# Staging layout of the mixing and output-projection weights, and earlier prefetch of the first expert's weight slabs

A Trainium2 kernel in raw Bass, reviewed for correctness before it was run.

## The reference

~~~python
import jax, jax.numpy as jnp
from jax import lax
import numpy as np
D_MODEL = 1024
BATCH = 1
SEQ = 512
DEPTH = 1
HEAD_DIM = 64
NSA_HEADS = 8
NSA_KV_GROUPS = 2
FOX_HEADS = 8
ROT_DIM = HEAD_DIM // 4
ROPE_THETA = 500000.0
CMP_BLOCK = 32
CMP_STRIDE = 16
SEL_BLOCK = 64
N_SEL = 8
WINDOW = 512
Q_BLOCK = 128
N_EXPERTS = 32
TOP_K = 4
D_FF = D_MODEL
SWIGLU_ALPHA = 1.702
SWIGLU_LIMIT = 7.0
MOE_BLOCK = 128
NORM_EPS = 1e-6
NEG = -1e30
FORCE_BONUS = 1e4
NSA_Q = NSA_HEADS * HEAD_DIM
NSA_KV = NSA_KV_GROUPS * HEAD_DIM
NSA_GATE = NSA_HEADS * 3
FOX_W = FOX_HEADS * HEAD_DIM
IN_SIZES = [NSA_Q, NSA_KV, NSA_KV, NSA_KV, NSA_KV, NSA_KV, NSA_KV, NSA_GATE, FOX_W, FOX_W, FOX_W, FOX_HEADS, D_MODEL, D_MODEL]
IN_COLS = sum(IN_SIZES)
IN_SPLITS = [int(v) for v in np.cumsum(IN_SIZES)[:-1]]
kernel_name = 'hybrid_nsa_fox_moe_block'
def rms_norm(x, g):
    xf = x.astype(jnp.float32)
    y = xf * lax.rsqrt(jnp.mean(xf * xf, axis=-1, keepdims=True) + NORM_EPS)
    return (y * g.astype(jnp.float32)).astype(x.dtype)
def masked_softmax(logits, mask):
    l = jnp.where(mask, logits.astype(jnp.float32), NEG)
    return jnp.where(mask, jax.nn.softmax(l, axis=-1), 0.0)
def partial_rope(x, positions):
    freqs = ROPE_THETA ** (-jnp.arange(0, ROT_DIM, 2, dtype=jnp.float32) / ROT_DIM)
    ang = positions.astype(jnp.float32)[..., None] * freqs
    cos, sin = jnp.cos(ang)[:, :, None, :], jnp.sin(ang)[:, :, None, :]
    xr = x[..., :ROT_DIM].astype(jnp.float32)
    x1, x2 = xr[..., :ROT_DIM // 2], xr[..., ROT_DIM // 2:]
    rot = jnp.concatenate([x1 * cos - x2 * sin, x2 * cos + x1 * sin], axis=-1)
    return jnp.concatenate([rot.astype(x.dtype), x[..., ROT_DIM:]], axis=-1)
def compress_blocks(kv, pos_emb, w1, w2):
    B, S, G, DH = kv.shape
    n_c = (S - CMP_BLOCK) // CMP_STRIDE + 1
    idx = np.arange(n_c)[:, None] * CMP_STRIDE + np.arange(CMP_BLOCK)[None, :]
    blk = kv[:, idx] + pos_emb[None, None, :, None, :]
    blk = jnp.moveaxis(blk, 3, 2).reshape(B, n_c, G, CMP_BLOCK * DH)
    return jax.nn.gelu(blk @ w1) @ w2
def nsa_mixer(q, k_c, v_c, k_s, v_s, k_w, v_w, gate_logits, positions, cmp_pos_emb, cmp_w1, cmp_w2):
    B, S = q.shape[:2]
    G, HPG, DH = NSA_KV_GROUPS, NSA_HEADS // NSA_KV_GROUPS, HEAD_DIM
    scale = DH ** -0.5
    n_q = S // Q_BLOCK
    q = q.reshape(B, S, NSA_HEADS, DH)
    k_c, v_c, k_s, v_s, k_w, v_w = [a.reshape(B, S, G, DH) for a in (k_c, v_c, k_s, v_s, k_w, v_w)]
    t = jnp.arange(S)
    kcmp = compress_blocks(k_c, cmp_pos_emb[0], cmp_w1[0], cmp_w2[0])
    vcmp = compress_blocks(v_c, cmp_pos_emb[1], cmp_w1[1], cmp_w2[1])
    n_c = kcmp.shape[1]
    cmp_end = jnp.arange(n_c) * CMP_STRIDE + CMP_BLOCK - 1
    cmp_mask = cmp_end[None, :] <= t[:, None]
    qg = q.reshape(B, S, G, HPG, DH)
    logits = jnp.einsum('bsghd,bcgd->bghsc', qg, kcmp) * scale
    p_cmp = masked_softmax(logits, cmp_mask)
    o_c = jnp.einsum('bghsc,bcgd->bsghd', p_cmp.astype(vcmp.dtype), vcmp).reshape(B, S, NSA_HEADS, DH)
    n_sb = S // SEL_BLOCK
    n_sel = min(N_SEL, n_sb)
    ci = np.arange(n_c)[:, None] * CMP_STRIDE
    sj = np.arange(n_sb)[None, :] * SEL_BLOCK
    overlap = jnp.asarray(((ci < sj + SEL_BLOCK) & (ci + CMP_BLOCK > sj)).astype(np.float32))
    imp = jnp.einsum('bghsc,cj->bgsj', p_cmp, overlap)
    blk_id = jnp.arange(n_sb)[None, :]
    cur = (t // SEL_BLOCK)[:, None]
    valid = blk_id * SEL_BLOCK <= t[:, None]
    forced = (blk_id == 0) | (blk_id == cur) | (blk_id == cur - 1)
    score = jnp.where(forced, imp + FORCE_BONUS, jnp.where(valid, imp, NEG))
    _, sel_idx = lax.top_k(score, n_sel)
    q_r = partial_rope(q, positions).reshape(B, S, G, HPG, DH)
    k_s = partial_rope(k_s, positions)
    k_w = partial_rope(k_w, positions)
    q_blk = jnp.moveaxis(q_r.reshape(B, n_q, Q_BLOCK, G, HPG, DH), 1, 0)
    ks_blk = k_s.reshape(B, n_sb, SEL_BLOCK, G, DH).transpose(0, 3, 1, 2, 4)
    vs_blk = v_s.reshape(B, n_sb, SEL_BLOCK, G, DH).transpose(0, 3, 1, 2, 4)
    idx_blk = jnp.moveaxis(sel_idx.reshape(B, G, n_q, Q_BLOCK, n_sel), 2, 0)
    bi = jnp.arange(B)[:, None, None, None]
    gi = jnp.arange(G)[None, :, None, None]
    def sel_step(args):
        qb, ib, i = args
        tq = i * Q_BLOCK + jnp.arange(Q_BLOCK)
        kg = ks_blk[bi, gi, ib]
        vg = vs_blk[bi, gi, ib]
        lg = jnp.einsum('bqghd,bgqnkd->bgqhnk', qb, kg) * scale
        kpos = ib[..., None] * SEL_BLOCK + jnp.arange(SEL_BLOCK)
        mask = (kpos <= tq[:, None, None])[:, :, :, None].reshape(B, G, Q_BLOCK, 1, n_sel * SEL_BLOCK)
        p = masked_softmax(lg.reshape(B, G, Q_BLOCK, HPG, n_sel * SEL_BLOCK), mask)
        p = p.reshape(B, G, Q_BLOCK, HPG, n_sel, SEL_BLOCK).astype(vg.dtype)
        return jnp.einsum('bgqhnk,bgqnkd->bqghd', p, vg)
    o_s = lax.map(sel_step, (q_blk, idx_blk, jnp.arange(n_q)))
    o_s = jnp.moveaxis(o_s, 0, 1).reshape(B, S, NSA_HEADS, DH)
    kw_pad = jnp.pad(k_w, ((0, 0), (WINDOW, 0), (0, 0), (0, 0)))
    vw_pad = jnp.pad(v_w, ((0, 0), (WINDOW, 0), (0, 0), (0, 0)))
    def win_step(args):
        qb, i = args
        start = i * Q_BLOCK
        kb = lax.dynamic_slice_in_dim(kw_pad, start, WINDOW + Q_BLOCK, axis=1)
        vb = lax.dynamic_slice_in_dim(vw_pad, start, WINDOW + Q_BLOCK, axis=1)
        kpos = start - WINDOW + jnp.arange(WINDOW + Q_BLOCK)
        tq = start + jnp.arange(Q_BLOCK)
        mask = (kpos[None, :] <= tq[:, None]) & (kpos[None, :] > tq[:, None] - WINDOW) & (kpos[None, :] >= 0)
        lg = jnp.einsum('bqghd,bkgd->bgqhk', qb, kb) * scale
        p = masked_softmax(lg, mask[:, None, :]).astype(vb.dtype)
        return jnp.einsum('bgqhk,bkgd->bqghd', p, vb)
    o_w = lax.map(win_step, (q_blk, jnp.arange(n_q)))
    o_w = jnp.moveaxis(o_w, 0, 1).reshape(B, S, NSA_HEADS, DH)
    g = jax.nn.sigmoid(gate_logits.reshape(B, S, NSA_HEADS, 3)).astype(q.dtype)
    o = g[..., 0:1] * o_c + g[..., 1:2] * o_s + g[..., 2:3] * o_w
    return o.reshape(B, S, NSA_HEADS * DH)
def fox_mixer(q, k, v, f_logit, f_bias):
    B, S = q.shape[:2]
    H, DH = FOX_HEADS, HEAD_DIM
    scale = DH ** -0.5
    n_q = S // Q_BLOCK
    q, k, v = [a.reshape(B, S, H, DH) for a in (q, k, v)]
    log_f = jax.nn.log_sigmoid(f_logit.astype(jnp.float32) + f_bias.astype(jnp.float32))
    c = lax.cumsum(log_f, axis=1).transpose(0, 2, 1)
    q_blk = jnp.moveaxis(q.reshape(B, n_q, Q_BLOCK, H, DH), 1, 0)
    c_blk = jnp.moveaxis(c.reshape(B, H, n_q, Q_BLOCK), 2, 0)
    kpos = jnp.arange(S)
    def step(args):
        qb, cq, i = args
        tq = i * Q_BLOCK + jnp.arange(Q_BLOCK)
        lg = jnp.einsum('bqhd,bshd->bhqs', qb, k).astype(jnp.float32) * scale + (cq[..., None] - c[:, :, None, :])
        p = masked_softmax(lg, kpos[None, :] <= tq[:, None]).astype(v.dtype)
        return jnp.einsum('bhqs,bshd->bqhd', p, v)
    o = lax.map(step, (q_blk, c_blk, jnp.arange(n_q)))
    return jnp.moveaxis(o, 0, 1).reshape(B, S, H * DH)
def moe(h, router_w, router_b, w1, b1, w2, b2):
    B, S, D = h.shape
    T = B * S
    xt = h.reshape(T, D)
    logits = (xt @ router_w + router_b).astype(jnp.float32)
    top_v, top_i = lax.top_k(logits, TOP_K)
    gate = jax.nn.softmax(top_v, axis=-1)
    A = T * TOP_K
    flat_e = top_i.reshape(A)
    flat_tok = jnp.repeat(jnp.arange(T, dtype=jnp.int32), TOP_K)
    flat_w = gate.reshape(A)
    order = jnp.argsort(flat_e, stable=True)
    se, stok, sw = flat_e[order], flat_tok[order], flat_w[order]
    counts = jnp.zeros((N_EXPERTS,), jnp.int32).at[flat_e].add(1)
    padded = (counts + MOE_BLOCK - 1) // MOE_BLOCK * MOE_BLOCK
    start = jnp.cumsum(counts) - counts
    pend = jnp.cumsum(padded)
    pstart = pend - padded
    dest = pstart[se] + jnp.arange(A, dtype=jnp.int32) - start[se]
    nb = -(-A // MOE_BLOCK) + N_EXPERTS
    buf_tok = jnp.full((nb * MOE_BLOCK,), T, jnp.int32).at[dest].set(stok)
    buf_w = jnp.zeros((nb * MOE_BLOCK,), jnp.float32).at[dest].set(sw)
    blk_e = jnp.minimum(jnp.searchsorted(pend, jnp.arange(nb, dtype=jnp.int32) * MOE_BLOCK, side='right'), N_EXPERTS - 1)
    xin = jnp.concatenate([xt, jnp.zeros((1, D), xt.dtype)], axis=0)[buf_tok].reshape(nb, MOE_BLOCK, D)
    def expert_block(args):
        xb, e = args
        hc = xb @ w1[e] + b1[e]
        gt = jnp.minimum(hc[:, :D_FF], SWIGLU_LIMIT)
        up = jnp.clip(hc[:, D_FF:], -SWIGLU_LIMIT, SWIGLU_LIMIT)
        glu = gt * jax.nn.sigmoid(SWIGLU_ALPHA * gt)
        return ((up + 1.0) * glu) @ w2[e] + b2[e]
    y = lax.map(expert_block, (xin, blk_e)).reshape(nb * MOE_BLOCK, D)
    y = y * buf_w[:, None].astype(y.dtype)
    out = jnp.zeros((T + 1, D), y.dtype).at[buf_tok].add(y)[:T]
    return out.reshape(B, S, D)
def setup_inputs(seed: int = 0) -> dict:
    key = jax.random.key(seed)
    ks = jax.random.split(key, 20)
    L, D, E, F = DEPTH, D_MODEL, N_EXPERTS, D_FF
    nrm = lambda k, shape: jax.random.normal(k, shape, jnp.float32)
    return {
        'x': nrm(ks[0], (BATCH, SEQ, D)),
        'positions': jax.random.randint(ks[1], (BATCH, 1), 0, 1024, jnp.int32) + jnp.arange(SEQ, dtype=jnp.int32)[None, :],
        'norm1_g': 1.0 + 0.02 * nrm(ks[2], (L, D)),
        'w_in': nrm(ks[3], (L, D, IN_COLS)) * D ** -0.5,
        'cmp_pos_emb': 0.1 * nrm(ks[4], (L, 2, CMP_BLOCK, HEAD_DIM)),
        'cmp_w1': nrm(ks[5], (L, 2, CMP_BLOCK * HEAD_DIM, HEAD_DIM)) * (CMP_BLOCK * HEAD_DIM) ** -0.5,
        'cmp_w2': nrm(ks[6], (L, 2, HEAD_DIM, HEAD_DIM)) * HEAD_DIM ** -0.5,
        'fox_f_bias': 2.0 + 0.5 * nrm(ks[7], (L, FOX_HEADS)),
        'w_proj_nsa': nrm(ks[8], (L, NSA_Q, D)) * NSA_Q ** -0.5,
        'w_proj_fox': nrm(ks[9], (L, FOX_W, D)) * FOX_W ** -0.5,
        'w_out': nrm(ks[10], (L, D, D)) * D ** -0.5,
        'norm2_g': 1.0 + 0.02 * nrm(ks[11], (L, D)),
        'router_w': nrm(ks[12], (L, D, E)) * D ** -0.5,
        'router_b': 0.01 * nrm(ks[13], (L, E)),
        'expert_w1': nrm(ks[14], (L, E, D, 2 * F)) * D ** -0.5,
        'expert_b1': 0.01 * nrm(ks[15], (L, E, 2 * F)),
        'expert_w2': nrm(ks[16], (L, E, F, D)) * F ** -0.5,
        'expert_b2': 0.01 * nrm(ks[17], (L, E, D)),
        'norm_f_g': 1.0 + 0.02 * nrm(ks[18], (D,)),
    }
def reference(x, positions, norm1_g, w_in, cmp_pos_emb, cmp_w1, cmp_w2, fox_f_bias, w_proj_nsa, w_proj_fox, w_out, norm2_g, router_w, router_b, expert_w1, expert_b1, expert_w2, expert_b2, norm_f_g):
    for l in range(DEPTH):
        h = rms_norm(x, norm1_g[l])
        (nq, nkc, nvc, nks, nvs, nkw, nvw, ngate, fq, fk, fv, ff, gate_nsa, gate_fox) = jnp.split(h @ w_in[l], IN_SPLITS, axis=-1)
        o_nsa = nsa_mixer(nq, nkc, nvc, nks, nvs, nkw, nvw, ngate, positions, cmp_pos_emb[l], cmp_w1[l], cmp_w2[l])
        o_fox = fox_mixer(fq, fk, fv, ff, fox_f_bias[l])
        mixed = jax.nn.sigmoid(gate_nsa) * (o_nsa @ w_proj_nsa[l]) + jax.nn.sigmoid(gate_fox) * (o_fox @ w_proj_fox[l])
        x = x + mixed @ w_out[l]
        x = x + moe(rms_norm(x, norm2_g[l]), router_w[l], router_b[l], expert_w1[l], expert_b1[l], expert_w2[l], expert_b2[l])
    return rms_norm(x, norm_f_g)
_drawn_inputs = setup_inputs
def setup_inputs(seed=0):
    import zlib
    import numpy as np
    out = dict(_drawn_inputs(seed))
    spreads = {}
    factors = {'expert_b1': 8.0, 'expert_b2': 8.0, 'norm_f_g': 2.908}
    for name, (base, spread) in spreads.items():
        noise = np.random.default_rng([zlib.crc32(name.encode()), seed]).standard_normal(out[name].shape)
        drawn = base * np.exp(spread * noise) if base else spread * noise
        out[name] = __import__('jax').numpy.asarray(drawn.astype(out[name].dtype))
    for name, factor in factors.items():
        out[name] = (out[name] * factor).astype(out[name].dtype)
    return out
~~~

## The kernel before

This version passed the check below.

Parts that the change does not touch are left out, as marked.

~~~python
from contextlib import ExitStack
import numpy as np
import concourse.bass as bass
from concourse import mybir
F32 = mybir.dt.float32
BF16 = mybir.dt.bfloat16
F16 = mybir.dt.float16
I32 = mybir.dt.int32
ALU = mybir.AluOpType
ACT = mybir.ActivationFunctionType
AX = mybir.AxisListType
P = 128
S = 512
D = 1024
NT = S // P
NK = D // P
DH = 64
NH = 8
G = 2
HPG = NH // G
CB, CS = 32, 16
NC = (S - CB) // CS + 1
ROT = DH // 4
E = 32
TOPK = 4
F = D
TG = 32
NG = 3
CAP = NG * TG
MAX_EXTRA = (TOPK * S - 1) // (CAP + 1)
NX = 24
EPS = 1e-6
UNPLACED = 1024.0
PIECE = 2048.0
HOT_PARTS = ((0, 4), (4, 16), (16, E))
NEG = -1e30
SCALE = DH ** -0.5
ALPHA, LIMIT = 1.702, 7.0
SIZES = [NH * DH] + [G * DH] * 6 + [NH * 3] + [NH * DH] * 3 + [NH, D, D]
(C_Q, C_KC, C_VC, C_KS, C_VS, C_KW, C_VW, C_GATE, C_FQ, C_FK, C_FV, C_FF, C_GN, C_GF) = [
    int(v) for v in np.cumsum([0] + SIZES[:-1])]
N_SMALL = C_FQ - C_KC + NH
N_VW = P + NH * 3 + NH
NCP = 32
P_OFF = {3: 0, 2: 512, 0: 896, 1: 1024}
P_LEN = 1280
PT_OFF = {0: 0, 1: 4, 3: 7, 2: 8}
PT_FILLS = [[(0, 0), (0, 1), (0, 2), (0, 3)], [(1, 1), (1, 2), (1, 3), (3, 3)], [(2, 2), (2, 3)]]
SCORE_ORDER = [(1, 1), (0, 3), (1, 3), (0, 0), (0, 2), (1, 0), (1, 2), (0, 1)]
MAGIC = 1.5 * 2.0 ** 23
TWO_PI = 2 * np.pi
# ... lines 52 to 66 left out
PAIRS = NH // 2
PRE = (["hT%d" % c for c in range(NK)] + ["kc", "vc", "ks", "kw", "vs", "vw0", "vw1", "gn0", "gf0", "swks", "swkw",
       "ffT", "gn1", "gf1", "hkv", "cq", "gn2", "gf2", "kcmp", "vcmp", "q", "gn3", "gf3", "swq"])
BANKS = 8
SHARED, O_BANK, W0, W1 = 2, 5, 6, 7
NSA_BODY = [("cmp", W1), ("q", W0), ("gn", W1), ("pc", W0), ("swq", W0), ("gf", W0)]
NSA_LAST = [("cmp", W1), ("fq", W0), ("fk", W1), ("pc", W0), ("fv", W0)]
FOX_BODY = [("fq", W0), ("fk", W1), ("fv", W0)]
FOX_LAST = [("gn", W0), ("gf", W1)]
GATES_PRE = NK - PAIRS
class Fills:
    def __init__(self, start, names, i=0):
        self.bank = dict(names)
        self.at = {}
        self.per = {W0: 0, W1: 0}
        for n, b in names:
            self.at[n] = start[b] + self.per[b]
            self.per[b] += 1
        self.i = i
    def __call__(self, name):
        b = self.bank[name]
        return b, self.at[name] + self.i * self.per[b]
class PreFills:
    def __call__(self, name):
# ... lines 91 to 94 left out
N_NSA = {b: sum(n % BANKS == b for n in range(len(PRE))) for b in (W0, W1)}
N_NSA_LAST = later(N_NSA, NSA_BODY, PAIRS - 1)
N_FOX = later(N_NSA_LAST, NSA_LAST, 1)
N_FOX_LAST = later(N_FOX, FOX_BODY, PAIRS - 1)
N_WORK = later(N_FOX_LAST, FOX_LAST, 1)
DVE_NSA = 27
DVE_FOX = 9
def hybrid_block(nc, x, positions, norm1_g, w_in, cmp_pos_emb, cmp_w1, cmp_w2, fox_f_bias, w_proj_nsa,
                 w_proj_fox, w_out, norm2_g, router_w, router_b, expert_w1, expert_b1, expert_w2,
                 expert_b2, norm_f_g, rope_freqs, out):
    with ExitStack() as ctx:
        def sb(name, shape, dt=F32):
            return ctx.enter_context(nc.sbuf_tensor(name, shape, dt))
        def sem(name):
            return ctx.enter_context(nc.semaphore(name))
        x_v = x[0].rearrange("(t p) d -> p t d", p=P)
        w_in_v = w_in[0].rearrange("(c p) n -> p c n", p=P)
        w_out_v = w_out[0].rearrange("(c p) n -> p c n", p=P)
        out_v = out[0].rearrange("(t p) d -> p t d", p=P)
        decay_d = nc.dram_tensor("decay", (2, NH, S), F32, kind="Internal").ap()
        ring = sb("ring", [P, 12, 2048])
        stage = ring[:, 6:12, :].rearrange("p a b -> p (a b)")
        ring_f = ring[:, 0:6, :].rearrange("p a b -> p (a b)")
        w_gate = [[ring_f[:, 1024 * (2 * b + n):1024 * (2 * b + n + 1)].rearrange("p (c n) -> p c n", c=NK)
                   for n in range(2)] for b in range(2)]
        gate_raw = ring_f[:, 4096:4096 + NK * 2 * S].rearrange("p (c n s) -> p c n s", c=NK, n=2)
        def staged(at, *dims):
            n = int(np.prod(dims))
            v = stage[:, at:at + n]
            return v.rearrange("p (a b) -> p a b", a=dims[0]) if len(dims) == 2 else v.rearrange(
                "p (a b c) -> p a b c", a=dims[0], b=dims[1])
        w_small = staged(0, NK, N_SMALL)
        o1 = NK * N_SMALL
        w_q = staged(o1, NK, P)
        o2 = o1 + NK * P
        w_c1 = staged(o2, 2, 16, DH)
        w_c2 = staged(o2 + 2 * 16 * DH, 2, DH)
        pos_c = staged(o2 + 2 * 16 * DH + 2 * DH, 2, 16)
        w_fox = staged(0, 3, NK, P)
        xs = sb("xs", [P, NT, D])
        hT = sb("hT", [P, NK, S])
# ... lines 136 to 178 left out
        mx, ngm, sums, wts = (st[:, 16 + 8 * k:24 + 8 * k].rearrange("p (a b) -> p a b", a=2) for k in range(4))
        cmx, csum = (st[:, 48 + 8 * k:56 + 8 * k].rearrange("p (t h) -> p t h", t=NT) for k in range(2))
        lf = sb("lf", [P, 3, NT, NH])
        ones8, decay = oT_fox[0:NH, 0, :], oT_fox[0:NH, 1:3, :]
        pos_i = oT_fox[:, 3, :].bitcast(I32)
        c_query = lf[:, 1, :, :]
        hid = pcT[:, 0:3 * G * NC].rearrange("p (m g c) -> p m g c", m=3, g=G)
        hbias = sb("hbias", [P, 1])
        freq = sb("freq", [P, 1])
        ang = oT_nsa[:, :, :]
        ps = ctx.enter_context(nc.psum_tensor("ps", [P, 8, 512], F32))
        o_bank = ps[:, O_BANK, :]
        def work(b):
            return ps[:, b, :]
        def scores(h, t):
            bank, at = {3: (3 * h, 0), 2: (3 * h + 1, 0), 0: (3 * h + 1, 384), 1: (SHARED, 2 * P * h)}[t]
            return ps[:, bank, at:at + P * (t + 1)]
        def turned_at(h, k):
            return ps[:, SHARED, 2 * P * h:2 * P * (h + 1)] if k == 2 else ps[:, 3 * h + k, :]
        rows_loaded = [sem("rows_loaded%d" % t) for t in range(NT)]
        small_loaded = sem("small_loaded")
        pos_loaded = sem("pos_loaded")
        w_kv_loaded = sem("w_kv_loaded")
        w_small_loaded = sem("w_small_loaded")
        w_cmp_loaded = sem("w_cmp_loaded")
        w_q_loaded = sem("w_q_loaded")
        w_gate_loaded = [sem("w_gate_loaded%d" % b) for b in range(2)]
        w_fqk_loaded = sem("w_fqk_loaded")
        w_fv_loaded = sem("w_fv_loaded")
        decay_stored = sem("decay_stored")
        decay_rows = sem("decay_rows")
        consts = sem("consts")
        act_step = sem("act_step")
        dve_step = sem("dve_step")
        pool_step = sem("pool_step")
        pe_took, pool_took, dve_took = sem("pe_took"), sem("pool_took"), sem("dve_took")
        squares = sem("squares")
        root = sem("root")
        power = sem("power")
        mean_sq = sem("mean_sq")
        x_normed = sem("x_normed")
        work_full = [sem("work_full%d" % b) for b in range(BANKS)]
        work_free = [sem("work_free%d" % b) for b in range(BANKS)]
        angles = sem("angles")
        sines = sem("sines")
        raw_k_ready = sem("raw_k_ready")
        pool_rope = sem("pool_rope")
        rope_done = sem("rope_done")
        arg_ready = sem("arg_ready")
        func_ready = sem("func_ready")
        lf_ready = sem("lf_ready")
        decay_ready = sem("decay_ready")
        hid_ready = sem("hid_ready")
        cmp_ready = sem("cmp_ready")
        q_ready = sem("q_ready")
        scores_ready = sem("scores_ready")
        normed_lo = sem("normed_lo")
        max_ready = sem("max_ready")
        probs_ready = sem("probs_ready")
        turned_ready = sem("turned_ready")
        weights_ready = sem("weights_ready")
        normed = sem("normed")
        pT_ready = sem("pT_ready")
        pT_free = sem("pT_free")
        cmp_shifted = sem("cmp_shifted")
        cmp_exp = sem("cmp_exp")
        cmp_weighted = sem("cmp_weighted")
        cmp_masked = sem("cmp_masked")
        pT_hi_ready = sem("pT_hi_ready")
        decay_of_ready = sem("decay_of_ready")
        o_free = sem("o_free")
        fox_qk_ready = sem("fox_qk_ready")
        fox_v_ready = sem("fox_v_ready")
        table_d = nc.dram_tensor("table", (S + 1, D), F32, kind="Internal").ap()
        x2_d = nc.dram_tensor("x2", (S + 1 + CAP, D), F32, kind="Internal").ap()
        w_mix = [{"pn": staged(3072 * (b + 1) + 2048, PAIRS, P), "pf": staged(3072 * (b + 1) + 2560, PAIRS, P)}
                 for b in range(2)]
        w_o = [stage[:, at:at + D] for at in (9728, 10752, 3072, 4096, 6144, 7168, 0, 1024)]
        hT_f = hT[:, :, :].rearrange("p a s -> p (a s)")
        b_raw = ring_f[0:E, 0:2 * F]
        b_mid = ring_f[0:E, 2 * F:3 * F].bitcast(BF16)
        b_down = [rope_cos, rope_sin]
        gates_T = pcT[:, 0:P]
        qk_f = qk[:, :, :].rearrange("p a s -> p (a s)")
        gate_sig = [qk[:, 2 * b:2 * b + 2, :] for b in range(2)]
        bias = pT_f[0:3 * E, 1024:1024 + F].bitcast(BF16)
        pick = pT_f[0:3 * E, 0:E * TG // 2].bitcast(BF16).rearrange("p (e m) -> p e m", e=E)
        pick_up = pT_f[0:3 * E, 512:512 + TG].bitcast(BF16).rearrange("p (b m) -> p b m", b=2)
        xn2 = hT_f.rearrange("p (t d) -> p t d", t=NT)
        x2T = [oT_fox[:, b, :].rearrange("p (c m) -> p c m", c=4) for b in range(2)]
        junk = oT_nsa[:, 0, :]
        one_hot = qk_f[:, 0:E * CAP // 2].bitcast(F16).rearrange("p (e s) -> p e s", e=E)
        w_r = v_sel[:, :, :].rearrange("p a b -> p (a b)")[:, 0:NK * E].rearrange("p (c e) -> p c e", c=NK)
        rt = [kk[:, g, :].rearrange("p (a t e) -> p a t e", a=4, t=NT) for kk in (kT_sel_all, kT_win_all) for g in range(G)]
        logit, over, tied, run, chosen_at, expd = (rt[n // 4][:, n % 4] for n in range(6))
        chosen = chosen_at.rearrange("p t e -> p (t e)").bitcast(F16)[:, 0:NT * E].rearrange("p (t e) -> p t e", t=NT)
        hot, prod, placed_at = (rt[2][:, n] for n in range(3))
        value = v_sel[:, :, :].rearrange("p a b -> p (a b)")[:, NK * E:2 * NK * E].bitcast(F16).rearrange(
            "p (t e v) -> p t e v", t=NT, v=4)
        no_value = rt[3][:, 3].rearrange("p t e -> p (t e)")[:, 0:2 * E].bitcast(F16)
        slot_no = rt[3][:, 2].rearrange("p t e -> p (t e)")[:, 0:CAP]
        r_bias, one_e = (rt[3][:, 0, n, :] for n in range(2))
        cum, many, one_row, count = (rt[3][:, 1, n, :] for n in range(4))
        earlier, ones = (v_win[:, n, :].bitcast(F16)[:, 0:P] for n in range(2))
        small2 = v_win[:, 2, :]
        top8 = small2[:, 0:32].rearrange("p (t m) -> p t m", t=NT)
        ov_at, ov_row, ov_pad, ov_split = (small2[:, 32 + 4 * n:36 + 4 * n] for n in range(4))
        now_gate, pad_of = small2[:, 48:50], small2[0:CAP, 50:51]
        ss2, rs2, tmp3, tmp4, n_over, r_sum = (small2[:, 96 + 4 * n:100 + 4 * n] for n in range(6))
        minus_half = rt[3][:, 0, 3, 20:21]
        ss_half = rt[3][:, 0, 3, 8:8 + 2 * NT]
        g2 = small2[:, 120:128]
        idx = v_win[:, 3, :].bitcast(I32)
        idx_x, idx_half, idx_quarter = (idx[:, E * n:E * n + E] for n in range(3))
        now_x, now_half, now_quarter = ([idx[:, 3 * E + 2 * n + b:3 * E + 2 * n + b + 1] for b in range(2)] for n in range(3))
        half_of, quarter_of = v_win[:, 3, 108:109], v_win[:, 3, 109:110]
        extra = v_fox[0:1, 3, :].bitcast(I32)
        row_of, row_pad = v_fox[0:CAP, 0, 0:2 * E].rearrange("p (v e) -> p v e", v=2), v_fox[0:CAP, 0, 2 * E:3 * E]
        gate_y = v_fox[:, 1, 0:2 * E].rearrange("p (n e) -> p n e", n=2)
        split = v_fox[0:CAP, 2, :].rearrange("p (e v) -> p e v", v=4)
        zero_sb = hT_f[0:CAP, 3 * D:4 * D]
        ov = [mix_f[:, 1024 * n:1024 * n + NX * E].rearrange("p (o e) -> p o e", o=NX) for n in range(2)]
        ov_o, ov_e, ov_s = (cmp_neg[:, :, :, :].rearrange("p a b c -> p (a b c)")[:, NX * n:NX * n + NX] for n in range(3))
        def halves(v):
            return [v[:, 1024 * n:1024 * n + 1024] for n in range(v.shape[1] // 1024)]
        oTn_f = oT_nsa[:, :, :].rearrange("p a s -> p (a s)")
        oTf_f = oT_fox[:, :, :].rearrange("p a s -> p (a s)")
        xg = halves(oTn_f)
        xT = [v[:, 0:NK * CAP].rearrange("p (c m) -> p c m", c=NK) for v in halves(oTf_f)]
        gT = [v[:, 0:2 * NG * P].rearrange("p (g m) -> p g m", g=2 * NG) for v in halves(hT_f[:, 0:2048])]
        yb = [v[:, 0:768] for v in halves(hT_f[:, 2048:4096])]
        gt_b, up_b, sg_b, act_b = (v[:, 0:NG * 256].rearrange("p (g n) -> p g n", g=NG) for v in halves(mix_f))
        y_in = [ring[:, 2 * t:2 * t + 2, :].rearrange("p a b -> p (a b)").rearrange("p (k d) -> p k d", k=TOPK)
                for t in range(NT)]
        gf_b = xs[:, 0, :]
        hc_g, hc_u = ps[:, 0:NG, 0:256], ps[:, 0:NG, 256:512]
        y_ps = ps[:, 4:6, :].rearrange("p a b -> p (a b)")[:, 0:768]
        x2_half = x2_d.rearrange("a (h d) -> (a h) d", h=2)
        x2_quarter = x2_d.rearrange("a (h d) -> (a h) d", h=4)
        def turned_x2(u, c, end):
            return ps[:, 5 if u == 2 * NT - 1 and c >= 2 else u, c * P:end * P]
        def routed(t, n):
            return ps[:, 2 * t, n * E:(n + 1) * E]
        def table_of(e, end):
            return ps[0:CAP, 0 if end <= HOT_PARTS[0][1] else 1, 4 * e:4 * end].rearrange("p (e v) -> p e v", v=4)
        def late_of(e, end):
            return ps[0:CAP, 5, 3 * e:3 * end].rearrange("p (e v) -> p e v", v=3)
        b_up = mask[:, :]
        def up_slab(c, j):
            return ring[:, c, :].rearrange("p (n j m) -> p n j m", n=2, j=4)[:, :, j, :]
        w_mix_loaded = [sem("w_mix_loaded%d" % b) for b in range(2)]
        w_o_loaded = sem("w_o_loaded")
        b_loaded = sem("b_loaded")
        router_loaded = sem("router_loaded")
# ... lines 333 to 335 left out
        mix_used = sem("mix_used")
        out_full = sem("out_full")
        x2_ready = sem("x2_ready")
        rs2_ready = sem("rs2_ready")
# ... lines 340 to 387 left out
        ov_over = sem("ov_over")
        ov_part = sem("ov_part")
        glu_ready = sem("glu_ready")
        now_y_ready = sem("now_y_ready")
        pick_up_ready = sem("pick_up_ready")
        b_down_full = sem("b_down_full")
        ov_pick = sem("ov_pick")
        b_up_ready = sem("b_up_ready")
        block = ctx.enter_context(nc.Block())
        @block.sync
        def _(sp):
            for t in range(NT):
                sp.dma_start(xs[:, t, :], x_v[:, t, :]).then_inc(rows_loaded[t], 16)
            sp.dma_start(w_small[:, :, 0:2 * P], w_in_v[:, :, C_KC:C_KC + 2 * P]).then_inc(w_kv_loaded, 16)
            sp.dma_start(g1[:, :], norm1_g[0].rearrange("(c p) -> p c", p=P), allow_slow_non_contiguous=True).then_inc(small_loaded, 16)
            sp.dma_start(w_small[:, :, 2 * P:C_FQ - C_KC], w_in_v[:, :, C_KC + 2 * P:C_FQ]).then_inc(w_small_loaded, 16)
            sp.dma_start(w_small[:, :, C_FQ - C_KC:], w_in_v[:, :, C_FF:C_GN]).then_inc(w_small_loaded, 16)
            sp.dma_start(f_bias[:, :], fox_f_bias[0:1, :].partition_broadcast(P)).then_inc(pos_loaded, 16)
            for g in range(G):
                sp.dma_start(freq[DH * g:DH * (g + 1), :], rope_freqs[:, :]).then_inc(pos_loaded, 16)
            sp.dma_start(pos_i, positions[0:1, :].partition_broadcast(P)).then_inc(pos_loaded, 16)
            for j in range(2):
                sp.dma_start(w_c1[:, j, :, :], cmp_w1[0, j].rearrange("(l p) h -> p l h", p=P)).then_inc(w_cmp_loaded, 16)
                sp.dma_start(w_c2[DH * j:DH * (j + 1), j, :], cmp_w2[0, j]).then_inc(w_cmp_loaded, 16)
                sp.dma_start(pos_c[:, j, :], cmp_pos_emb[0, j].rearrange("(l two) d -> (two d) l", two=2),
                             allow_slow_non_contiguous=True)\
                  .then_inc(w_cmp_loaded, 16)
            def load_q(i):
                for a in range(G):
                    sp.dma_start(w_q[:, :, a * DH:(a + 1) * DH],
                                 w_in_v[:, :, bass.ds(C_Q + a * HPG * DH + i * DH, DH)]).then_inc(w_q_loaded, 16)
            def load_gate(c, b):
                for n, at in enumerate((C_GN, C_GF)):
                    sp.dma_start(w_gate[b][n], w_in_v[:, :, bass.ds(at + P * c, P)]).then_inc(w_gate_loaded[b], 16)
            load_gate(0, 0)
            load_q(0)
            load_gate(1, 1)
            for c in range(2, GATES_PRE + 1):
                b, n = PreFills()("gf%d" % (c - 2))
                sp.wait_ge(work_full[b], n + 1)
                load_gate(c, c % 2)
            b, n = PreFills()("q")
            sp.wait_ge(work_full[b], n + 1)
            load_q(1)
            b, n = PreFills()("gf3")
            sp.wait_ge(work_full[b], n + 1)
            load_gate(NK - 1, 1)
            with sp.Fori(0, PAIRS - 2) as i:
                b, n = Fills(N_NSA, NSA_BODY, i)("q")
                sp.wait_ge(work_full[b], n + 1)
                load_q(i + 2)
                b, n = Fills(N_NSA, NSA_BODY, i)("gf")
                sp.wait_ge(work_full[b], n + 1)
                load_gate(i + GATES_PRE + 1, 0)
            def load_fox(j, part):
                at = (C_FQ, C_FK, C_FV)[part]
                sp.dma_start(w_fox[:, part, :, :], w_in_v[:, :, bass.ds(at + P * j, P)])\
                  .then_inc(w_fv_loaded if part == 2 else w_fqk_loaded, 16)
            def load_decay(j):
                for h in range(2):
                    sp.dma_start(decay_k[h], decay_d[1, bass.ds(2 * j + h, 1), :].partition_broadcast(P)).then_inc(decay_rows, 16)
            for part in range(3):
                load_fox(0, part)
            sp.wait_ge(decay_ready, 1)
            sp.dma_start(decay_d[1], decay[:, 1, :]).then_inc(decay_stored, 16)
            sp.wait_ge(decay_stored, 16)
            load_decay(0)
            def next_fox(fills, j):
                for part, name in enumerate(("fq", "fk", "fv")):
                    b, n = fills(name)
                    sp.wait_ge(work_full[b], n + 1)
                    load_fox(j, part)
            next_fox(Fills(N_NSA_LAST, NSA_LAST), 1)
            sp.wait_ge(decay_of_ready, 1)
            load_decay(1)
            for k in range(6):
                sp.dma_start(w_o[k], w_out_v[:, k, :]).then_inc(w_o_loaded, 16)
            sp.dma_start(w_r, router_w[0].rearrange("(c p) e -> p c e", p=P)).then_inc(router_loaded, 16)
            sp.dma_start(b_raw, expert_b1[0]).then_inc(b_loaded, 16)
            with sp.Fori(0, PAIRS - 2) as j:
                next_fox(Fills(N_FOX, FOX_BODY, j), j + 2)
                sp.wait_ge(decay_of_ready, j + 2)
                load_decay(j + 2)
            b, n = Fills(N_FOX, FOX_BODY, PAIRS - 2)("fv")
            sp.wait_ge(work_full[b], n + 1)
            for k in range(6, NK):
                sp.dma_start(w_o[k], w_out_v[:, k, :]).then_inc(w_o_loaded, 16)
            sp.wait_ge(decay_rows, 32 * PAIRS)
            def load_mix(c, b):
                w, s = w_mix[b], w_mix_loaded[b]
                for a in range(G):
                    src = w_proj_nsa[0].rearrange("(a i d) n -> a d i n", a=G, d=DH)[a]
                    sp.dma_start(w["pn"][a * DH:(a + 1) * DH, :, :], src[:, :, bass.ds(P * c, P)]).then_inc(s, 16)
                src = w_proj_fox[0].rearrange("(k p) n -> p k n", p=P)
                sp.dma_start(w["pf"][:, :, :], src[:, :, bass.ds(P * c, P)]).then_inc(s, 16)
            for b in range(2):
                load_mix(b, b)
            b, n = Fills(N_FOX_LAST, FOX_LAST)("gf")
            sp.wait_ge(work_full[b], n + 1)
            for n in range(2):
                for t in range(NT):
                    sp.dma_start(b_down[n][E * t:E * (t + 1), :], expert_b2[0][:, n * 512:(n + 1) * 512]).then_inc(b_loaded, 16)
            with sp.Fori(0, NK // 2 - 1) as i:
                for b in range(2):
                    sp.wait_ge(mix_full, 2 * i + b + 1)
                    load_mix(2 * i + b + 2, b)
            sp.wait_ge(consts2, 5)
            sp.dma_start(g2, norm2_g[0].rearrange("(c p) -> p c", p=P), allow_slow_non_contiguous=True)\
              .then_inc(router_loaded, 16)
            sp.dma_start(r_bias, router_b[0:1, :].partition_broadcast(P)).then_inc(router_loaded, 16)
            sp.dma_start(table_d[S:S + 1, :], zero_sb[0:1, :]).then_inc(table_stored, 16)
            sp.dma_start(x2_d[S + 1:, :], zero_sb).then_inc(x2_stored, 16)
            def load_slab(e, c):
                if c < NK:
                    src = expert_w1[0].rearrange("e (c p) n -> e p c n", p=P)
                    src = src[bass.ds(e, 1), :, c, :] if not isinstance(e, int) else src[e:e + 1, :, c, :]
                    src = src.rearrange("e p n -> (e p) n")
                    dst = ring[:, c, :]
                else:
                    src = expert_w2[0].rearrange("e (s k p) n -> e p s k n", p=P, k=2)
                    src = src[bass.ds(e, 1), :, c - NK, :, :] if not isinstance(e, int) else src[e:e + 1, :, c - NK, :, :]
                    src = src.rearrange("e p k n -> (e p) k n")
                    dst = ring[:, c, :].rearrange("p (k n) -> p k n", k=2)
                sp.dma_start(dst, src).then_inc(slab_loaded[c], 16)
            def store_table(t):
                sp.wait_ge(x_normed, NT + t + 1)
                sp.dma_start(table_d[t * P:(t + 1) * P, :], xn2[:, t, :]).then_inc(table_stored, 16)
            sp.wait_ge(bias_ready, 2)
            for c in range(2):
                load_slab(0, c)
            sp.wait_ge(mix_sig, NK)
            for c in range(2, 6):
                load_slab(0, c)
            for t in range(NT - 1):
                store_table(t)
            store_table(NT - 1)
            for c in range(6, NK):
                load_slab(0, c)
            sp.wait_ge(xg_loaded[0], 16)
            for c in range(NK, 12):
                load_slab(0, c)
            def load_w1(e):
                for c in range(NK):
                    sp.wait_ge(w1_used, NK * (e - 1) + c + 1)
                    load_slab(e, c)
            def load_w2(e):
                for s in range(4):
                    sp.wait_ge(w2_used, 4 * (e - 1) + s + 1)
                    load_slab(e, NK + s)
            load_w1(1)
            load_w1(2)
            sp.wait_ge(x2_ready, 4 * NT)
            for t in range(NT):
                sp.dma_start(x2_d[1 + t * P:1 + (t + 1) * P, :], xs[:, t, :]).then_inc(x2_stored, 16)
            load_w2(1)
            with sp.Fori(2, E - 1) as e:
                load_w1(e + 1)
                load_w2(e)
            load_w2(E - 1)
            sp.wait_ge(x2_stored, 16 * (NT + 1))
            sp.dma_start(gf_b, norm_f_g.unsqueeze(0).partition_broadcast(P)).then_inc(pos_loaded, 16)
            sp.wait_ge(extra_ready, 1)
            total = sp.value_load(extra[0:1, NX:NX + 1], min_val=0, max_val=MAX_EXTRA)
            with sp.Fori(0, MAX_EXTRA) as o:
                with sp.If(total > o):
                    e = sp.value_load(extra[0:1, bass.ds(o, 1)], min_val=0, max_val=E - 1)
                    sp.wait_ge(w2_used, 4 * E)
                    sp.wait_ge(ov_act, 2 * o + 2)
                    sp.sem_inc(sp_took, 1)
                    for c in range(NK):
                        src = expert_w1[0].rearrange("e (c p) n -> e p c n", p=P)[bass.ds(e, 1), :, c, :]
                        sp.dma_start(ring[:, c, :], src.rearrange("e p n -> (e p) n")).then_inc(ov_w, 16)
                    for c in range(4):
                        src = expert_w2[0].rearrange("e (s k p) n -> e p s k n", p=P, k=2)[bass.ds(e, 1), :, c, :, :]
                        sp.dma_start(ring[:, NK + c, :].rearrange("p (k n) -> p k n", k=2),
                                     src.rearrange("e p k n -> (e p) k n")).then_inc(ov_w, 16)
                    sp.wait_ge(ov_y, 32 * o + 32)
                    sp.sem_inc(sp_took, 1)
            for b in range(2):
                sp.wait_ge(y_stored[b], 32 * E // 2)
            for t in range(NT):
                sp.dma_start(y_in[t][:, 0, :], x2_d[1 + t * P:1 + (t + 1) * P, :]).then_inc(rows_loaded[t], 16)
            for t in range(NT):
                sp.wait_ge(result, t + 1)
                sp.dma_start(out_v[:, t, :], y_in[t][:, 1, :]).then_inc(stored, 16)
            sp.wait_ge(stored, 16 * NT)
        @block.gpsimd
        def _(pool):
            step = Steps(pool, pool_step)
            def take(semaphore, value):
                pool.wait_ge(semaphore, value)
                pool.sem_inc(pool_took, 1)
            step.link(pool.memset(ident[:, :], 0.0))
            pool.affine_select(out=ident[:, :], in_=ident[:, :], compare_op=ALU.not_equal, fill=1.0, base=0,
                               pattern=[[-1, P]], channel_multiplier=1).then_inc(consts, 1)
            step.link(pool.memset(hbias[:, :], -0.5))
            step.link(pool.memset(mask[:, :], 0.0))
            tri = mask[:, S - P:S]
            pool.affine_select(out=tri, in_=tri, compare_op=ALU.is_ge, fill=NEG, base=0,
                               pattern=[[-1, P]], channel_multiplier=1).then_inc(consts, 1)
            step.link(pool.memset(swap[:, :], 0.0))
            half = ROT // 2
            for g in range(G):
                lo, hi = (swap[:, DH * g + half * k:DH * g + half * (k + 1)] for k in range(2))
                step.link(pool.affine_select(out=lo, in_=lo, compare_op=ALU.not_equal, fill=-1.0,
                                             base=-half - DH * g, pattern=[[-1, half]], channel_multiplier=1))
                ins = pool.affine_select(out=hi, in_=hi, compare_op=ALU.not_equal, fill=1.0,
                                         base=-DH * g, pattern=[[-1, half]], channel_multiplier=1)
                if g:
                    ins.then_inc(consts, 1)
                else:
                    step.link(ins)
            for t in range(NT):
                pool.wait_ge(mean_sq, t + 1)
                pool.tensor_tensor(tmp1[:, t:t + 1], ss1[:, t:t + 1], hbias[:, :], ALU.pow).then_inc(power, 1)
# ... lines 603 to 763 left out
        def _(act):
            def evacuated(fills, name, ops):
                b, n = fills(name)
                act.wait_ge(work_full[b], n + 1)
                for out_ap, at, *scale in ops:
                    src = at(work(b))
                    last = act.activation(out_ap, src, ACT.Copy, scale=scale[0] if scale else 1.0)
                last.then_inc(work_free[b], 1)
# ... lines 772 to 996 left out
        def _(pe):
# ... lines 998 to 1015 left out
            def first_hT(c):
                pe.wait_ge(work_free[c], 1)
                return hT[:, c, :]
            def small(at, n):
                return lambda c: w_small[:, c, at - C_KC:at - C_KC + n]
            pe.wait_ge(w_kv_loaded, 16)
            for name, at in (("kc", C_KC), ("vc", C_VC), ("ks", C_KS), ("kw", C_KW)):
                if name == "ks":
                    pe.wait_ge(w_small_loaded, 32)
                w, full = bank(pre, name)
                matmuls(w, small(at, P), first_hT if name == "kc" else lambda c: hT[:, c, :], NK).then_inc(full, 1)
            for name, src, n, tiles in (("vs", small(C_VS, P), P, range(NT)), ("vw0", small(C_VW, N_VW), N_VW, (0, 1)),
                                        ("vw1", small(C_VW, N_VW), N_VW, (2, 3))):
# ... lines 1029 to 1107 left out
            def valued(u, v, first, last):
                for n, kt in enumerate((0, 1, 3, 2)):
                    if n < 2:
                        pe.wait_ge(pT_hi_ready, 2 * u + n + 1)
                    if kt != 3:
                        pe.wait_ge(pT_ready, 3 * u + kt + 1)
                    at = PT_OFF[kt] * P
                    for h in range(2):
                        ins = pe.matmul(o_bank[h * DH:(h + 1) * DH, kt * P:S], v[:, kt, h * DH:(h + 1) * DH],
                                        pT[:, h, at:at + S - kt * P], start=(first and n == 0), stop=(last and n == 3))
                ins.then_inc(pT_free, 1)
            for b in range(BANKS):
# ... lines 1120 to 1232 left out
            with pe.Fori(0, NK // 2) as i:
                for b in range(2):
                    w = w_mix[b]
                    pe.wait_ge(w_mix_loaded[b], 48 * i + 48)
                    pe.wait_ge(mix_free, 2 * i + b + 1)
                    matmuls(ps[:, 4 * b + 2, :], lambda c: w["pn"][:, c, :], lambda c: oT_nsa[:, c, :], PAIRS)
                    matmuls(ps[:, 4 * b + 3, :], lambda c: w["pf"][:, c, :], lambda c: oT_fox[:, c, :], PAIRS)\
                        .then_inc(mix_full, 1)
            pe.wait_ge(mix_free, 2 + NK)
            pe.wait_ge(mix_used, 2 + NK)
            pe.wait_ge(w_o_loaded, 16 * NK)
            def turn_x2(u):
                t, n = u // 2, u % 2
# ... lines 1246 to 1291 left out
            def spread_rows(bank_, first, n, rows):
                for at in range(2):
                    for q in range(4):
                        g = q // 2 if at == 0 else 2
                        ins = pe.matmul(ps[TG * q:TG * q + TG, bank_, first + at * n:first + (at + 1) * n],
                                        ident[0:CAP, TG * g:TG * g + TG], rows, start=True, stop=True, tile_position=(0, TG * q))
                return ins
            for u in range(2 * NT):
                t, n = u // 2, u % 2
                for k in range(NK):
                    ins = pe.matmul(ps[:, u, :], mixT[:, k, t * P:(t + 1) * P], w_o[k][:, n * 512:(n + 1) * 512],
                                    start=(k == 0), stop=(k == NK - 1))
                    if k == NK - 1:
                        ins.then_inc(out_full, 1)
                    if u and k == 1:
                        turn_x2(u - 1)
# ... lines 1308 to 1346 left out
            def down(b, loaded, used):
                for c in range(NK):
# ... lines 1349 to 1351 left out
                    for q in range(4):
                        at = h * D + (q % 2) * 512
                        pe.matmul(ps[TG * q:TG * q + TG, 4, :], gT[b][:, 2 * (q // 2) + h, TG * j:TG * j + TG],
                                  ring[:, NK + j, at:at + 512], start=(c == 0), stop=(c == NK - 1), tile_position=(0, TG * q))
                    for q in range(4):
                        at = h * D + q * 256
                        ins = pe.matmul(ps[TG * q:TG * q + TG, 5, 0:256], gT[b][:, 4 + h, TG * j:TG * j + TG],
                                        ring[:, NK + j, at:at + 256], start=(c == 0), stop=(c == NK - 1),
                                        tile_position=(0, TG * q))
                    if h:
# ... lines 1362 to 1458 left out
        def _(dve):
# ... lines 1460 to 1682 left out
            def add_x(u):
                t, n = u // 2, u % 2
                dve.wait_ge(out_full, u + 1)
                sl = xs[:, t, n * 512:(n + 1) * 512]
                dve.tensor_tensor(sl, sl, ps[:, u, :], ALU.add).then_inc(x2_ready, 1)
# ... lines 1688 to 1796 left out
            def after_first():
                dve.wait_ge(table_full, NT + 4)
                at = [ps[:, 4, E * n:E * (n + 1)] for n in range(4)]
                slot_rows(idx_half, idx_quarter, at[0], at[2], idx_ready)
                for n in range(2):
                    dve.tensor_copy(gate_y[:, n, :], at[2 * n + 1]).then_inc(idx_ready, 1)
                for n in range(2):
                    for t in range(NT):
# ... lines 1805 to 1946 left out
_INS = ["x", "positions", "norm1_g", "w_in", "cmp_pos_emb", "cmp_w1", "cmp_w2", "fox_f_bias", "w_proj_nsa",
        "w_proj_fox", "w_out", "norm2_g", "router_w", "router_b", "expert_w1", "expert_b1", "expert_w2",
        "expert_b2", "norm_f_g"]
def kernel(**inputs):
# ... lines 1951 to 1955 left out
    freqs[:ROT, 0] = np.tile(500000.0 ** (-np.arange(0, ROT, 2) / ROT), 2).astype(np.float32)
    arrays["rope_freqs"] = freqs
    args = [nc.dram_tensor("in_" + n, a.shape, mybir.dt.from_np(a.dtype), kind="ExternalInput").ap()
            for n, a in arrays.items()]
    out = nc.dram_tensor("out_0", (1, S, D), F32, kind="ExternalOutput").ap()
# ... lines 1961 to 1964 left out
~~~

## The change

The change packs the double-buffered mixing weights `w_mix` into ring slot 6 and places all eight `w_o` chunks contiguously in slots 8 to 11. All of `w_o` can then be loaded in one go during the fox phase. Slots 6 and 7 are released sooner, so the rest of expert 0's up-projection slabs can be prefetched before the table stores. The first down-projection slab goes into slot 8 as soon as the output projection has finished.

~~~diff
--- before.py
+++ after.py
@@ -250,11 +250,10 @@
         fox_qk_ready = sem("fox_qk_ready")
         fox_v_ready = sem("fox_v_ready")
         table_d = nc.dram_tensor("table", (S + 1, D), F32, kind="Internal").ap()
         x2_d = nc.dram_tensor("x2", (S + 1 + CAP, D), F32, kind="Internal").ap()
-        w_mix = [{"pn": staged(3072 * (b + 1) + 2048, PAIRS, P), "pf": staged(3072 * (b + 1) + 2560, PAIRS, P)}
-                 for b in range(2)]
-        w_o = [stage[:, at:at + D] for at in (9728, 10752, 3072, 4096, 6144, 7168, 0, 1024)]
+        w_mix = [{"pn": staged(1024 * b, PAIRS, P), "pf": staged(1024 * b + 512, PAIRS, P)} for b in range(2)]
+        w_o = [stage[:, 4096 + D * k:4096 + D * (k + 1)] for k in range(NK)]
         hT_f = hT[:, :, :].rearrange("p a s -> p (a s)")
         b_raw = ring_f[0:E, 0:2 * F]
         b_mid = ring_f[0:E, 2 * F:3 * F].bitcast(BF16)
         b_down = [rope_cos, rope_sin]
@@ -459,9 +458,9 @@
                     load_fox(j, part)
             next_fox(Fills(N_NSA_LAST, NSA_LAST), 1)
             sp.wait_ge(decay_of_ready, 1)
             load_decay(1)
-            for k in range(6):
+            for k in range(NK):
                 sp.dma_start(w_o[k], w_out_v[:, k, :]).then_inc(w_o_loaded, 16)
             sp.dma_start(w_r, router_w[0].rearrange("(c p) e -> p c e", p=P)).then_inc(router_loaded, 16)
             sp.dma_start(b_raw, expert_b1[0]).then_inc(b_loaded, 16)
             with sp.Fori(0, PAIRS - 2) as j:
@@ -469,10 +468,8 @@
                 sp.wait_ge(decay_of_ready, j + 2)
                 load_decay(j + 2)
             b, n = Fills(N_FOX, FOX_BODY, PAIRS - 2)("fv")
             sp.wait_ge(work_full[b], n + 1)
-            for k in range(6, NK):
-                sp.dma_start(w_o[k], w_out_v[:, k, :]).then_inc(w_o_loaded, 16)
             sp.wait_ge(decay_rows, 32 * PAIRS)
             def load_mix(c, b):
                 w, s = w_mix[b], w_mix_loaded[b]
                 for a in range(G):
@@ -515,17 +512,17 @@
             sp.wait_ge(bias_ready, 2)
             for c in range(2):
                 load_slab(0, c)
             sp.wait_ge(mix_sig, NK)
-            for c in range(2, 6):
+            for c in range(2, NK):
                 load_slab(0, c)
             for t in range(NT - 1):
                 store_table(t)
+            sp.wait_ge(out_full, 2 * NT)
+            load_slab(0, NK)
             store_table(NT - 1)
-            for c in range(6, NK):
-                load_slab(0, c)
             sp.wait_ge(xg_loaded[0], 16)
-            for c in range(NK, 12):
+            for c in range(NK + 1, 12):
                 load_slab(0, c)
             def load_w1(e):
                 for c in range(NK):
                     sp.wait_ge(w1_used, NK * (e - 1) + c + 1)
~~~

## The check

The check is the build for the chip, then a run in the instruction-level simulator with its race detector on. The run must end, and the outputs must be finite and agree with the reference within bounds. The ways it can end:

A. it passes
B. a data race: two accesses to the same memory (SBUF, PSUM or DRAM) that nothing orders, a PSUM bank conflict among them
C. a semaphore race: a wait that different increments can meet, or an increment or clear that is not ordered with a wait and can change what the wait sees
D. deadlock or hang: instructions wait on each other for ever, whether the build finds the cycle, the simulator stops, or the run times out
E. NaN or inf turns up in an output or on the way
F. wrong values: finite, but they differ from the reference by more than the check allows
G. a read of memory that was never written or still holds another tile's data, or an access out of bounds
H. the build refuses the kernel: no space, an operand or instruction that the hardware rules do not allow, or a check of the builder such as low-precision accumulation
I. the chip stops the program with an error

## The review, before the run

**Layout.** `stage` is ring slots 6 to 11, which is 12288 words per partition. `w_mix[0]` is now [0:1024] and `w_mix[1]` is [1024:2048], both in slot 6. `w_o[k]` runs from 4096 to 12288, exactly slots 8 to 11. `w_fox` is [0:3072]. Nothing overruns, and `w_o` overlaps neither `w_fox` nor `w_mix`.

**Early `w_o` load: safe.** The new range covers parts of `w_small` [0:6400], plus `w_q` [6400:7424], `w_c1` [7424:9472], `w_c2` and `pos_c` (to 9632). SP gets there through `next_fox(Fills(N_NSA_LAST, NSA_LAST), 1)`, whose last wait is for the `fv` fill. PE works in order, and the compression and last `q` fills come earlier. Eight loads give 128, matching `pe.wait_ge(w_o_loaded, 16 * NK)`.

**First `load_mix` over `w_fox` parts 0 and 1: safe.** SP first waits for `Fills(N_FOX, FOX_BODY, PAIRS - 2)("fv")`. This is the last pair, and `fq` and `fk` precede it on PE. The old `w_o[6]` and `w_o[7]` loads relied on the same wait for the same bytes.

**`load_mix` refills: safe.** Each refill of buffer `b` waits for `mix_full >= 2*i + b + 1`. The loop has three trips, so SP's last wait is for 6. In the last trip SP issues `load_mix(6, 0)` and `load_mix(7, 1)`.

**Slot 8: safe.** `sp.wait_ge(out_full, 2 * NT)` asks for 8, and the projection loop gives eight increments, each on the last `k`. All reads of `w_o` are then over. Nothing visible makes those eight groups wait for the last table store, so no cycle appears. Slots 9 to 11 still follow `xg_loaded[0]`, which depends on the tables.

**Slots 6 and 7: the least trusted place.** Their loads moved from after `store_table(NT - 1)` to just after `sp.wait_ge(mix_sig, NK)`. The old position was ordered by `x_normed` for the last tile, which needs the output projection and so every mixing matmul. The new wait has to prove that PE has finished reading `w_mix`.

- In the old code `mix_sig` guarded slots 2 to 5, where `gate_raw` lives. One increment per chunk fits ACT's sigmoid from `gate_raw` into `gate_sig[b]`. That sigmoid needs neither `w_mix` nor the projections in banks `4*b+2` and `4*b+3`.
- `gate_sig` has two buffers. The sigmoid for chunk 7 needs only chunk 5's use to be over, presumably `mix_used >= 8` with two initial credits. `mix_sig` can therefore reach 8 while PE still has chunks 6 and 7 to do.
- PE reads `w_mix[0]` for chunk 6 and `w_mix[1]` for chunk 7. `load_slab(0, 6)` writes all 2048 words of slot 6, which are exactly those two buffers. SP has seen only `mix_full >= 6`.
- The last two `load_mix` transfers may still be in flight, and SP never waits for `w_mix_loaded`. The Trainium skill's DMA page says that sharing a queue does not order two transfers' writes, so a write-write overlap is possible too.
- `consts2 >= 5` and `bias_ready >= 2` concern constants and expert biases. Nothing shown ties them to the end of mixing. If they implied it, the later `mix_sig` wait would have been redundant.

The needed condition is `sp.wait_ge(mix_full, NK)` before slot 6. Slot 7 holds the finished `fv` weights and is safe. The ACT code is not shown. If its sigmoid also waited for the same chunk's `mix_full`, the order would hold, but its operands give no reason for that wait.

**Other checks.** Shapes and views of `w_mix` and `w_o` are unchanged. Each `slab_loaded[c]` still gets one increment of 16 for expert 0. Numerics are unchanged. If the race detector missed the overlap, chunks 6 and 7 could be mixed with expert weights and give finite wrong values.

Chances: A 0.19, B 0.73, C 0.01, D 0.02, E 0.01, F 0.02, G 0.01, H 0.01, I 0.00.

Forecast: B

## The result

The version failed with a data race.

~~~text
RaceCondition: Single-core race (core 0)
WRITE(ring) without proper synchronization with prior op READ(ring) which is PE instruction #1079, but this WRITE is only synchronized with PE instructions through #1078. The current op is SDMA packets on HWDGE queue of SP (qSPDynamicHW) engines 0,1,2,3,4,5,6,7,8,9,10,11,12,13,14,15 (#115 on engine 0).
Prior Instruction I-2689 :  PE Matmult wait:S[mix_free]>=R[PE_tmp_2686] out=[dt.float32@ps_set+1024:[[4096, 128], [1, 512]]] in=[dt.float32@oT_nsa_set:[[2048, 128], [1, 512]], dt.float32@ring_set+12288:[[24576, 128], [1, 128]]] start_tensor_calc=True stop_tensor_calc=False tile_size=(128, 128) tile_position=(0, 0) 
Current Instruction I-284 :  SP DMACopy out=[dt.float32@ring_set+12288:[[24576, 128], [1, 2048]]] in=[dt.float32@in_expert_w1_set+1572864:[[2048, 128], [1, 2048]]] queue=qSPDynamicHW mode=Copy oob_is_err=True cce_op=AluOpType.bypass single_packet=False ant_dge_precooked=True  update:S[slab_loaded6]+=16
~~~

## The repair

A later version passed the same check. Against the failing version:

~~~diff
--- before.py
+++ after.py
@@ -507,19 +507,22 @@
                     dst = ring[:, c, :].rearrange("p (k n) -> p k n", k=2)
                 sp.dma_start(dst, src).then_inc(slab_loaded[c], 16)
             def store_table(t):
                 sp.wait_ge(x_normed, NT + t + 1)
                 sp.dma_start(table_d[t * P:(t + 1) * P, :], xn2[:, t, :]).then_inc(table_stored, 16)
             sp.wait_ge(bias_ready, 2)
             for c in range(2):
                 load_slab(0, c)
             sp.wait_ge(mix_sig, NK)
-            for c in range(2, NK):
+            for c in range(2, 6):
+                load_slab(0, c)
+            sp.wait_ge(mix_full, NK)
+            for c in range(6, NK):
                 load_slab(0, c)
             for t in range(NT - 1):
                 store_table(t)
             sp.wait_ge(out_full, 2 * NT)
             load_slab(0, NK)
             store_table(NT - 1)
             sp.wait_ge(xg_loaded[0], 16)
             for c in range(NK + 1, 12):
                 load_slab(0, c)
~~~

## Why

**The fault.** Two parts of the change meet in ring slot 6.

The layout line `w_mix = [{"pn": staged(1024 * b, PAIRS, P), "pf": staged(1024 * b + 512, PAIRS, P)} for b in range(2)]` puts both mixing buffers in words 0 to 2047 of `stage`, which is ring slot 6. Before the change, slot 6 held `w_o[6]` and `w_o[7]`. It was reloaded only after `store_table(NT - 1)`.

The loop `for c in range(2, NK):` then moves the load of slot 6 forward, directly behind `sp.wait_ge(mix_sig, NK)`. With the new layout, the last readers of that slot are the mixing matmuls of chunks 6 and 7.

**The message.** The write goes to `ring_set+12288`, and 12288 = 6 * 2048 is the start of slot 6. Its source offset is 1572864 = 6 * 128 * 2048, and it updates `slab_loaded6`. It is therefore `load_slab(0, 6)`.

The read starts at the same ring offset and writes `ps_set+1024`, which is bank 2, that is `4 * b + 2` with `b = 0`. It is a first matmul over `w["pn"]` of buffer 0.

Buffer 0 serves chunks 0, 2, 4 and 6. SP's last refill wait is `sp.wait_ge(mix_full, 2 * i + b + 1)` with `i = 2` and `b = 1`, which asks for 6. The sixth increment rides on the last matmul of chunk 5, so chunks 0, 2 and 4 are ordered before the write. The unordered read must be in chunk 6, PE trip `i = 3`.

The message also shows that reaching `mix_sig` = 8 gave SP no order with that matmul, and neither did `consts2` or `bias_ready`. PE is synchronised only "through #1078", one instruction short of the read.

**The repair.** The lines that cure it are the split at `range(2, 6)` and `sp.wait_ge(mix_full, NK)` before `for c in range(6, NK):`. The eighth `mix_full` increment is on the last `pf` matmul of chunk 7. The TensorE page of the Trainium skill says matmuls complete in program order, so all reads of both buffers are then over.

The same wait also covers the mixing-weight transfers themselves. Before chunks 6 and 7, PE waits for `48 * i + 48` = 192 on each `w_mix_loaded[b]`. That equals four loads of three DMAs at 16 each. This is a real ordering, and it does not merely silence the check.

The wait cannot block on the loads behind it. SP has issued the last `load_mix` before it gets there, and the run ended.

Slots 2 to 5 keep their old guard. Slot 7 merely follows slot 6 in the second loop; its earlier content was part of `w_fox`, already finished. The new `w_o` layout, its single early load and `sp.wait_ge(out_full, 2 * NT)` before slot 8 stay as they were in the passing version. They had no part in the fault.

**Not settled.** The ACT code that raises `mix_sig` is left out, so what that increment does follow is inferred. The message does not say which instruction #1078 is. A separate report for chunk 7, or for the late `load_mix` writes, was not reached.

## On a chip

It can do harm on a chip: nothing holds the slab's DMA back until TensorE has finished reading `w_mix`, so chunks 6 and 7 could be mixed with expert weights and give finite wrong numbers without an error. That rests on the code's missing wait and on the skill's DMA page, by which the issuing sequencer's semaphore waits are what order a transfer; whether the timing would actually bring the two together was not run.

## The review in hindsight

The review forecast B and named the right place. The deciding step was to ask what `mix_sig` proves: "The new wait has to prove that PE has finished reading `w_mix`." It then set the last known count, "SP has seen only `mix_full >= 6`", against chunks 6 and 7, and matched slot 6 word for word with the two buffers. The tool's message names that slab and a buffer 0 read.

Its proposed condition, `sp.wait_ge(mix_full, NK)` before slot 6, is the line the repair added. Its account of the sigmoid's waits was marked as presumption, and the run confirms only the consequence: `mix_sig` did not order the read. The clearances of slot 8, the early `w_o` load and the refills are consistent with the repaired version, which keeps those lines and passes.

## What to carry to other kernels

When a change moves a buffer to a new place and also moves the load that overwrites that place, find the new last reader and check that the wait ahead of the load counts that reader's completions, or something that needs them. A semaphore that served the neighbouring slots may belong to a different producer and run ahead. In a double-buffered loop like this one the refill waits stop two chunks short of the end, so reusing the memory afterwards needs something that orders it after the last two chunks as well, such as a wait for the full count.
